# A change to a kernel

A Trainium2 kernel in raw Bass. Each change is traced through the code before it is run; then its result is given, and at the end why.

## The inputs

From the reference program:

~~~python
D_MODEL = 1024
BATCH = 1
SEQ = 512
DEPTH = 4
DEC_BATCH = 1
DEC_SEQ = 32
PAST_LEN = 256
CHUNK = 64
EPS = 1e-6
NEG_INF = -1e30
MIXER_PATTERN = ('gla', 'band_attn', 'rglru')
GLA_HEADS = 4
GLA_DK = D_MODEL // 2 // GLA_HEADS
GLA_DV = D_MODEL // GLA_HEADS
GLA_GATE_RANK = 16
GLA_GATE_TAU = 16.0
GLA_IN = 2 * GLA_HEADS * GLA_DK + 2 * GLA_HEADS * GLA_DV
ATT_HEADS = 16
ATT_DH = D_MODEL // ATT_HEADS
ATT_PREV_CHUNKS = 8
ATT_BAND = ATT_PREV_CHUNKS * CHUNK
ATT_MAX_REL = 128
LRU_WIDTH = ((4 * D_MODEL // 3 + 255) // 256) * 256
LRU_BLOCKS = 16
LRU_BLOCK = LRU_WIDTH // LRU_BLOCKS
CONV_WIDTH = 4
LRU_C = 8.0
D_FF = ((8 * D_MODEL // 3 + 255) // 256) * 256
kernel_name = 'hybrid_streaming_encoder_step'
~~~

The reference program's inputs, by name, type and shape:

~~~text
x_prompt: float32 [1, 512, 1024]
x_sample: float32 [1, 32, 1024]
state_l0_gla: float32 [1, 4, 128, 256]
cache_l1_k: float32 [1, 256, 16, 64]
cache_l1_v: float32 [1, 256, 16, 64]
state_l2_h: float32 [1, 1536]
state_l2_conv: float32 [1, 3, 1536]
state_l3_gla: float32 [1, 4, 128, 256]
l0_norm_mix: float32 [1024]
l0_gla_w_in: float32 [1024, 3072]
l0_gla_w_gate_a: float32 [1024, 16]
l0_gla_w_gate_b: float32 [16, 512]
l0_gla_b_gate: float32 [512]
l0_gla_head_norm: float32 [256]
l0_gla_w_out: float32 [1024, 1024]
l0_norm_ffn: float32 [1024]
l0_ffn_w_in: float32 [1024, 5632]
l0_ffn_w_out: float32 [2816, 1024]
l1_norm_mix: float32 [1024]
l1_att_w_qkv: float32 [1024, 3072]
l1_att_rel_bias: float32 [16, 257]
l1_att_w_out: float32 [1024, 1024]
l1_norm_ffn: float32 [1024]
l1_ffn_w_in: float32 [1024, 5632]
l1_ffn_w_out: float32 [2816, 1024]
l2_norm_mix: float32 [1024]
l2_lru_w_in: float32 [1024, 3072]
l2_lru_conv_w: float32 [4, 1536]
l2_lru_conv_b: float32 [1536]
l2_lru_w_rgate: float32 [16, 96, 96]
l2_lru_b_rgate: float32 [1536]
l2_lru_w_igate: float32 [16, 96, 96]
l2_lru_b_igate: float32 [1536]
l2_lru_lambda: float32 [1536]
l2_lru_w_out: float32 [1536, 1024]
l2_norm_ffn: float32 [1024]
l2_ffn_w_in: float32 [1024, 5632]
l2_ffn_w_out: float32 [2816, 1024]
l3_norm_mix: float32 [1024]
l3_gla_w_in: float32 [1024, 3072]
l3_gla_w_gate_a: float32 [1024, 16]
l3_gla_w_gate_b: float32 [16, 512]
l3_gla_b_gate: float32 [512]
l3_gla_head_norm: float32 [256]
l3_gla_w_out: float32 [1024, 1024]
l3_norm_ffn: float32 [1024]
l3_ffn_w_in: float32 [1024, 5632]
l3_ffn_w_out: float32 [2816, 1024]
final_norm: float32 [1024]
~~~

## The kernel

This version passes the check below. Parts that the changes do not touch are left out, as marked.

~~~python
from contextlib import ExitStack
import concourse.bass as bass
from concourse import mybir
F32 = mybir.dt.float32
F32R = mybir.dt.float32r
U32 = mybir.dt.uint32
ALU = mybir.AluOpType
ACT = mybir.ActivationFunctionType
AX = mybir.AxisListType
ds = bass.ds
P = 128
D_MODEL, SEQ, DEC_SEQ, PAST = 1024, 512, 32, 256
TOK = SEQ + DEC_SEQ
HALF = TOK // 2
XT = D_MODEL // P
EPS = 1e-6
NEG_INF = -1e30
GLA_HEADS, GLA_DK, GLA_DV, GATE_RANK, GATE_TAU = 4, 128, 256, 16, 16.0
GATE_ROWS = 6 * GATE_RANK
CHUNK = 64
NCHUNK = SEQ // P
QT = SEQ // P
VT = GLA_DV // P
ATT_HEADS, ATT_DH, MAX_REL = 16, 64, 128
PAIRS = ATT_HEADS // 2
REL = 2 * MAX_REL + 1
BT_ROW = SEQ + P
CT = PAST // P
# ... lines 29 to 36 stand in the diff
LT = LRU_W // P
GT = 3
NGROUP = LT // GT
CPAD = CONV_W - 1
GATE_TILES = [[(0, 0), (1, 0)], [(0, 1), (1, 1), (2, 1)], [(1, 2), (2, 2)]]
GATE_LIST = [t for row in GATE_TILES for t in row]
GATE_SIDE = {(1, 0): (slice(0, 64), slice(0, 128)), (0, 1): (slice(96, 128), slice(0, 64)),
# ... lines 44 to 65 left out
LRU_ORDER = {lru_x(n): (1, n) for n in range(LT)} | {lru_g(n): (0, n) for n in range(LT)}
# ... lines 67 to 69 left out
KMAX = 12
KQ = XT // 2
# ... lines 72 to 75 left out
VEC_A = [("l0_norm_mix", XT), ("l0_norm_ffn", XT), ("l1_norm_mix", XT), ("l1_norm_ffn", XT),
# ... lines 77 to 79 left out
VEC_B = [("l2_lru_conv_b", LT), ("l2_lru_b_rgate", LT), ("l2_lru_b_igate", LT), ("l2_lru_lambda", LT),
         ("state_l2_h", LT), ("l2_lru_conv_w", CONV_W * LT)]
VEC_C = [("state_l2_conv", CPAD * LT)]
def columns(vectors):
    at, out = 0, {}
# ... lines 85 to 88 left out
COL_A, ROWS_A = columns(VEC_A)
# ... lines 90 to 95 left out
    at, base = 0, {}
# ... lines 97 to 107 left out
        for hf in range(2):
# ... lines 109 to 116 left out
def encoder_step(nc, d, o, layers=4):
# ... lines 118 to 130 left out
    with ctx:
        def sb(name, shape, dt=F32, c=ctx):
            return c.enter_context(nc.sbuf_tensor(name, shape, dt))
        def sem(name):
            return ctx.enter_context(nc.semaphore(name))
        x = sb("x", [P, XT, TOK])
        xg_hi = sb("xg_hi", [P, XT, TOK], F32R)
        xg_lo = sb("xg_lo", [P, XT, TOK], F32R)
        raws = sb("raw", [P, 2 * KMAX, P])
        raw = [raws[:, s * KMAX:(s + 1) * KMAX, :] for s in range(2)]
        w_his, w_los = sb("w_hi", [P, 2 * KMAX + KQ, P], F32R), sb("w_lo", [P, 2 * KMAX + KQ, P], F32R)
        w_hi, w_lo = ([t[:, s * (KMAX + KQ):s * (KMAX + KQ) + KMAX, :] for s in range(2)] for t in (w_his, w_los))
# ... lines 143 to 145 left out
        eps = sb("eps", [P, 1])
        vec_a = sb("vec_a", [P, ROWS_A])
# ... lines 148 to 151 left out
        rms5 = sb("rms5", [P, QT + 1])
        row_sq = sb("row_sq", [P, QT + 1])
        inv5 = sb("inv5", [P, QT + 1])
        rstd = sb("rstd", [P, TOK])
# ... lines 156 to 164 left out
            with ExitStack() as c:
                return make(lambda name, shape, dt=F32: sb(name, shape, dt, c))
# ... lines 167 to 174 stand in the diff
                xq = [sb(f"ffn_xq{n}", [P, 4, HALF], F32, c) for n in range(2)]
                sb("ffn_front1", [P, FH - 4, TOK], F32, c)
                tq = [sb(f"ffn_tq{n}", [P, 4, HALF], F32, c) for n in range(2)]
            b = dict(h_hi=a("h_hi", [P, FH, TOK], F32R), h_lo=a("h_lo", [P, FH, TOK], F32R), y=a("ffn_y", [P, 4, HALF]),
                     t_hi=a("ffn_t_hi", [P, 4, KQ, HALF], F32R), t_lo=a("ffn_t_lo", [P, 4, KQ, HALF], F32R),
                     raw_b=a("ffn_raw_b", [P, 2 * XT, P]), s=a("ffn_w_sums", [P, 4 * KQ, P]), xq=xq, tq=tq)
# ... lines 181 to 228 left out
        ST, FF, GL, AT, LR, EN = (with_region(m) for m in
                                  (make_start, make_ffn, make_gla, make_att, make_lru, make_end))
        slot = [ctx.enter_context(nc.psum_tensor(f"slot{s}", [P, 2, 512], F32)) for s in range(2)]
        aux = [ctx.enter_context(nc.psum_tensor(f"aux{i}", [P, 2, 512], F32)) for i in range(2)]
        A0, A1, A2, A3 = (aux[i // 2][:, i % 2, :] for i in range(4))
        def halves(ap):
            return ap.rearrange("p (a n) -> p a n", a=2)
# ... lines 236 to 244 stand in the diff
        s_mid, s_bm = sem("gla_mid"), sem("gla_b_from_mid")
        s_hi, s_lo, s_mm, s_free = sem("w_hi"), sem("w_lo"), sem("block_done"), sem("block_read")
        s_xt, s_x0, s_xhi, s_xlo = sem("x_turned"), sem("x_start"), sem("xg_hi"), sem("xg_lo")
        s_xsq, s_xad, s_sq = sem("x_square"), sem("square_added"), sem("squares_summed")
        s_st1, s_rms, s_inv, s_st2, s_rstd = (sem(n) for n in ("mean_mm", "rms", "inv_rms", "inv_spread", "inv_ready"))
        s_sg, s_h, s_hhi, s_hlo = sem("ffn_silu"), sem("ffn_h"), sem("h_hi"), sem("h_lo")
        s_rawb, s_ws, s_wh, s_wl, s_pr = (sem("seven_" + n) for n in ("raw_b_in", "w_sums", "w_hi", "w_lo", "product"))
        s_out7, s_dcp, s_tact, s_tdve, s_xd = sem("seven_summed"), sem("seven_d_b_copied"), sem("t_act"), sem("t_dve"), sem("x_from_scaled")
        s_wb, s_gm, s_z, s_abs, s_exp, s_ln, s_mn, s_g, s_b, s_e, s_df, s_ekd = (sem("gla_" + n) for n in (
            "gate_b_in", "gate_mm", "z", "abs", "exp", "ln", "min", "g", "cumsum", "exps", "diff", "exp_kd"))
        s_qe, s_ke, s_kd, s_vtm, s_vte, s_kdm, s_kde, s_atm, s_ate, s_um, s_s, s_om, s_oe, s_sil = (sem("gla_" + n) for n in (
# ... lines 256 to 262 stand in the diff
        s_kc = [sem(f"att_cache_in{c}") for c in range(2)]
        s_btm, s_tm, s_te, s_kvo, s_sm, s_sc, s_p, s_iv, s_pn, s_ptm, s_pte, s_pvm, s_ahi, s_alo = (
            sem("att_" + n) for n in ("bias_masked", "turned", "turned_read", "kv_out", "score_mm",
                                      "score", "prob", "inv_sum", "prob_normed", "prob_turned", "prob_read",
                                      "pv_mm", "y_hi", "y_lo"))
        s_qkh, s_qkl = sem("att_qk_hi"), sem("att_qk_lo")
        s_last, s_lastx = sem("att_last_pair_mm"), sem("att_last_pair_added")
# ... lines 270 to 289 left out
        def turn_bank(t, e):
            return (A3, A2)[e] if t in (2, 3) else A3[:, e * TURN_W[t]:(e + 1) * TURN_W[t]]
        def item(t):
            return (ALL, (t + 1) * P) if t < QT else (SAMPLE, PAST + DEC_SEQ)
        def heads_at(n):
            return [(h, n - GLA_STEPS * h) for h in range(GLA_HEADS) if 0 <= n - GLA_STEPS * h < 3 * GLA_STEPS]
# ... lines 296 to 301 stand in the diff
        def gate_slots(g):
            return {0: (50, 52, 57, 60, 62, 65), NGROUP - 1: (50, 53, 55, 57)}.get(g, (50, 54, 57, 59))
        def gate_bank(g, part, t):
            return aux[part % 2 if t == 1 or not g else t // 2]
        OUTER_BANK = (A1, A2, A3, A1, A0)
# ... lines 307 to 309 left out
        def w3(name):
            return d[name].rearrange("(k p) n -> p k n", p=P)
        def gain(name, m):
            return vec_a[:, ds(m + COL_A[name], 1)]
# ... lines 314 to 348 left out
        def w_raw(at):
            if s_buf[at] == "B":
                return FF["raw_b"], 0, KQ
            return (raws, 0, KMAX) if pair_at(*at) % 2 == 0 else (raws, KMAX, 0)
        def raw4(at, n):
            r, _, rest = w_raw(at)
            return tiles4(r, rest + n * KQ)
        def raw_apart(at):
            r, _, rest = w_raw(at)
# ... lines 358 to 367 stand in the diff
            return at.broadcast_to([P, XT, 3, GATE_RANK])
# ... lines 369 to 380 stand in the diff
                        sp.dma_start(ST["vec_rows"][at:at + rows, v, :], src.rearrange(form, p=P)).then_inc(s_vec, 16)
                        at += rows
# ... lines 383 to 408 left out
            for i in range(layers):
                pre, kind = f"l{i}_", MIXERS[i]
                b0 = base[i, "mix_in"]
                if kind == "gla":
# ... lines 413 to 418 left out
                    def load_state(h):
                        if h:
                            sp.wait_ge(s_om, 2 * (h + 4 * gl))
                        sp.dma_start(s_in[:, :], d[f"state_l{i}_gla"][0, h, :, :]).then_inc(s_sin, 16)
                    def store_states(h):
                        sp.wait_ge(s_s, (h + (4 * gl + 1)) * (NCHUNK + 1))
                        for n, src in zip((2, 3) if gl == 0 else (12, 13), (GL["s"][:, NCHUNK - 1, :], GL["s_out"][:, :])):
                            sp.dma_start(o[n][0, h, :, :], src).then_inc(s_sout, 16)
                    for n in range(1, GLA_BLOCKS):
                        if n < R0:
                            h, j = (n - 1) // 4, (n - 1) % 4
# ... lines 430 to 439 stand in the diff
                            store_states(h)
                            if h < GLA_HEADS - 1:
                                load_state(h + 1)
                elif kind == "att":
                    w = w3(pre + "att_w_qkv")
                    wo_att = w3(pre + "att_w_out")
# ... lines 446 to 460 left out
                    def load_part(n):
# ... lines 462 to 464 left out
                        elif n == 3 * PAIRS + EARLY:
# ... lines 466 to 470 left out
                            load(b0 + n, (b0 + n) % 2, wo_att[:, 0:kt, at:at + P], kt)
# ... lines 472 to 478 stand in the diff
                    for n in range(4, 3 * PAIRS + len(ATT_OUT)):
# ... lines 480 to 484 left out
                else:
                    w = w3(pre + "lru_w_in")
                    for n in range(LRU_BLOCKS):
                        part, tile = LRU_ORDER[n]
# ... lines 489 to 536 left out
            sp.dma_start(y_rows[:, 2:3, :], EN["rows"][:, 2:3, :]).then_inc(s_yo, 16)
            sp.wait_ge(s_ya, 1)
            sp.dma_start(y_rows[:, 3:4, :], EN["rows"][:, 3:4, :]).then_inc(s_yo, 16)
            sp.wait_ge(s_yd, 2)
            sp.dma_start(o[1][0], EN["rows"][SAMPLE, QT, :]).then_inc(s_yo, 16)
            sp.wait_ge(s_yd, 3)
            sp.dma_start(y_rows[:, 0:1, :], EN["rows"][:, 0:1, :]).then_inc(s_yo, 16)
# ... lines 544 to 550 stand in the diff
                if kt is None:
                    return
                act.wait_ge(s_raw[par], (b - par) * 8 + (16 + raw_off[par]))
                if not (isinstance(b, int) and b < 2):
                    act.wait_ge(s_mm, b - 1)
                if kt == "low":
                    act.activation(low_part(par, 0), low_raw(par), ACT.Copy).then_inc(s_hi, 1)
                else:
                    act.activation(w_hi[par][:, 0:kt, :], raw[par][:, 0:kt, :], ACT.Copy).then_inc(s_hi, 1)
            def xg_split(m, norm):
                act.activation(one(xg_hi, m), one(x, m), ACT.Copy, scale=gain(norm, m)).then_inc(s_xhi, 1)
            def x_square(k, m, par, first=False):
# ... lines 563 to 571 left out
                elif m > 2:
                    act.wait_ge(s_xad, m - 2)
                act.activation(sq_x[par][:, :], one(x, m), ACT.Square).then_inc(s_xsq, 1)
            def stat(k):
# ... lines 576 to 619 stand in the diff
                act.wait_ge(s_vc, 4)
# ... lines 621 to 623 left out
                act.activation(lam_t[0][:, :], lam_t[0][:, :], ACT.Exp, scale=-1.0).then_inc(s_le, 1)
            def gla(i, b0):
# ... lines 626 to 677 left out
                def head_rms(h):
# ... lines 679 to 681 left out
                    act.activation(GL["inv"][:, 0:SEQ], A0[:, :], ACT.Sqrt, bias=eps[:, 0:1])
                    act.activation(GL["inv"][:, SEQ:TOK], A1[:, 0:DEC_SEQ], ACT.Sqrt, bias=eps[:, 0:1]).then_inc(s_hrt, 1)
# ... lines 684 to 686 left out
                def y_split(m):
# ... lines 688 to 694 stand in the diff
                    if n == 35:
                        kd_rows(h)
                    if n in (38, 40):
                        v_rows(h, (38, 40).index(n))
                    if n in (58, 62):
                        o_read(h, (58, 62).index(n))
                    if n == 67:
                        head_rms(h)
                if b0:
# ... lines 704 to 713 stand in the diff
                        split(b0 + b + 1, (b0 + b + 1) % 2, XT)
# ... lines 715 to 722 left out
            def attention(i, b0):
                def probs(j, t):
                    z, (rows, w) = j * ITEMS + t, item(t)
                    for e in range(2):
# ... lines 727 to 730 left out
                        act.activation(AT["p"][r][rows, 0:w], AT["sc"][e][rows, 0:w], ACT.Exp, bias=AT["nmax"][rows, r:r + 1],
                                       scale=-1.0, accum_out=AT["tot"][rows, r:r + 1]).then_inc(s_p, 1)
# ... lines 733 to 827 left out
            def lru(i, b0):
# ... lines 829 to 840 left out
                def sigmoids(g, part):
                    w, tiles = gate_parts(g)[part]
# ... lines 843 to 1028 left out
            def t_x(i, q):
# ... lines 1030 to 1035 left out
                act.activation(xq[:, 2:4, :].rearrange("p a n -> p (a n)"), one(x, q + KQ), ACT.Copy,
                               scale=gain(norm, q + KQ)).then_inc(s_tact, 1)
# ... lines 1038 to 1097 left out
            for c, (cols, tiles) in enumerate(END_PARTS):
# ... lines 1099 to 1103 left out
                act.activation(EN["xf"][1][:, cols], one(x, XT - 1, cols), ACT.Copy,
                               scale=gain("final_norm", XT - 1)).then_inc(s_exf, 1)
                act.wait_ge(s_est, c + 1)
                act.activation(rms5[:, tiles[0]:tiles[-1] + 1], A2[:, 480 + tiles[0]:481 + tiles[-1]], ACT.Sqrt,
                               bias=eps[:, 0:1]).then_inc(s_erms, 1)
                act.wait_ge(s_einv, c + 1)
                act.activation(EN["rows"][:, t, 0:END_LAST], EN["rows"][:, t, 0:END_LAST], ACT.Copy, scale=inv5[:, t:t + 1])
                act.wait_ge(s_etn, c + 1)
                act.activation(EN["rows"][:, t, END_LAST:], END_AT[t], ACT.Copy,
                               scale=inv5[:, t:t + 1]).then_inc(s_ya, 1)
            act.wait_ge(s_ya, 2)
# ... lines 1115 to 1122 stand in the diff
            dve.memset(chunk_go[:, :], 1.0).then_inc(s_vk, 1)
            dve.wait_ge(s_vk, 2)
            dve.memset(chunk_go[:, 0:TOK:CHUNK], 0.0)
            dve.memset(eps[:, :], EPS).then_inc(s_vk, 1)
            def split(b, par, kt):
                if kt is None:
                    return
                dve.wait_ge(s_hi, b + 1)
                if kt == "low":
                    dve.tensor_tensor(low_part(par, 1), low_raw(par), low_part(par, 0).bitcast(F32),
                                      ALU.subtract).then_inc(s_lo, 1)
                else:
                    dve.tensor_tensor(w_lo[par][:, 0:kt, :], raw[par][:, 0:kt, :], w_hi[par][:, 0:kt, :].bitcast(F32),
                                      ALU.subtract).then_inc(s_lo, 1)
# ... lines 1137 to 1140 left out
            def xg_split(m, norm, u):
                dve.wait_ge(s_xhi, u + 1)
                dve.scalar_tensor_tensor(one(xg_lo, m), one(x, m), gain(norm, m), one(xg_hi, m).bitcast(F32),
                                         ALU.mult, ALU.subtract).then_inc(s_xlo, 1)
            def read(b, par, dst, rows=P):
                dve.wait_ge(s_mm, b + 1)
                dve.tensor_tensor(halves(dst), slot[par][0:rows, :, 0:HALF], halves(rstd[0:rows, :]),
                                  ALU.mult).then_inc(s_free, 1)
# ... lines 1149 to 1151 left out
            def stat_inv(k):
                dve.wait_ge(s_rms, k + 1)
                dve.reciprocal(inv5[:, :], rms5[:, :]).then_inc(s_inv, 1)
            def stat_take(k, dst):
                dve.wait_ge(s_st2, k + 1)
                dve.tensor_copy(dst[:, 0:SEQ], A3[:, :])
# ... lines 1158 to 1180 stand in the diff
                for v, (dst, rows) in enumerate(((vec_b, ROWS_B), (vec_c, ROWS_C)), 1):
                    dve.tensor_copy(dst[:, :], A0[:, v * P:v * P + rows]).then_inc(s_vc, 1)
            def decays_of_lru():
                e, z, z2, poly, tmp, low = lam_t
# ... lines 1185 to 1214 left out
            def gla(i, b0):
# ... lines 1216 to 1311 left out
                def y_rest(m):
                    dve.wait_ge(s_yhi, gl * XT + m + 1)
# ... lines 1314 to 1320 stand in the diff
                    if n == 28:
# ... lines 1322 to 1335 left out
                    if n in (70, 71):
# ... lines 1337 to 1345 stand in the diff
                    gate_weights()
                    stat_take(stat_of[i, "mix"], rstd)
# ... lines 1348 to 1366 stand in the diff
                    b, k = n // XT + 1, n % XT
# ... lines 1368 to 1380 left out
            def attention(i, b0):
# ... lines 1382 to 1406 left out
                def low_part(j, n):
                    name, cols = QK_COLS[n]
                    dve.wait_ge(s_qkh, 2 * j + n + 1)
                    dve.tensor_tensor(AT[name + "_lo"][:, :], AT[name][j % 2][:, cols], AT[name + "_hi"][:, :].bitcast(F32),
                                      ALU.subtract).then_inc(s_qkl, 1)
# ... lines 1412 to 1843 left out
        def _(pe):
            def turn(out, in_, at=0):
# ... lines 1846 to 1869 stand in the diff
                    turn(A0[:, v * P:v * P + rows], ST["vec_rows"][0:rows, v, :]).then_inc(s_vt, 1)
            def k_step(par, k, kt, hi, lo, k0=0, bank=None):
                for w, a, at in ((w_hi, hi, 0), (w_hi, lo, 1), (w_lo, hi, 2)):
                    for hf in range(2):
# ... lines 1874 to 1883 stand in the diff
            def mm_block(b, par, kt, hi, lo, ready=None, hooks={}, between=None, low=False, bank=None, free=None):
                pe.wait_ge(s_lo, b + 1)
                if not (isinstance(b, int) and b < 2):
                    pe.wait_ge(s_free, b - 1 if free is None else free)
                for k in range(kt):
                    if k in hooks:
                        hooks[k]()
                    if ready:
                        pe.wait_ge(ready[0], ready[1](k))
                    ins = low_step(par, k) if low else k_step(par, k, kt, hi, lo, bank=bank)
                    if k == kt - 1:
                        ins.then_inc(s_mm, 1)
                    if between:
                        between(k)
# ... lines 1898 to 1917 left out
            def stat_spread(k):
                pe.wait_ge(s_inv, k + 1)
                for t in range(QT):
                    turn(A3[:, t * P:(t + 1) * P], inv5[:, t:t + 1].broadcast_to([P, P]))
                turn(A2[:, 0:DEC_SEQ], inv5[SAMPLE, QT:QT + 1].broadcast_to([DEC_SEQ, P]), P - DEC_SEQ).then_inc(s_st2, 1)
            def first_two(i, b0, k, seen, low=False):
                p0 = b0 % 2
# ... lines 1925 to 1950 stand in the diff
                def gate(h):
                    q = h + 4 * gl
# ... lines 1953 to 1960 stand in the diff
                    wb = GL["wb"][:, h * P:(h + 1) * P]
                    pe.matmul(A2[:, 0:HALF], wb, GL["low"][:, 0:HALF], start=True, stop=True)
                    pe.matmul(A3[:, 0:HALF], wb, GL["low"][:, HALF:TOK], start=True, stop=True).then_inc(s_gm, 1)
# ... lines 1964 to 2008 left out
                def out(h, j, t):
# ... lines 2010 to 2020 left out
                    if t:
                        cols = slice(t * P, (t + 1) * P)
# ... lines 2023 to 2025 left out
                def mean_sq(h):
                    pe.wait_ge(s_hp, h + 4 * gl + 1)
# ... lines 2028 to 2034 stand in the diff
                        scores(h)
# ... lines 2036 to 2047 left out
                    if n in (55, 57, 59, 61):
                        m = 2 * (55, 57, 59, 61).index(n)
                        for at in (m, m + 1):
                            out(h, at // QT, at % QT)
# ... lines 2052 to 2058 stand in the diff
                    def step(k):
                        for h, n in heads_at((b - 1) * XT + k):
# ... lines 2061 to 2067 stand in the diff
                    z, (q, k) = j * ITEMS + t, (AT["q"][j % 2], AT["k"][j % 2])
                    if t == 0:
# ... lines 2070 to 2162 left out
                def part(n, between=None):
# ... lines 2164 to 2253 left out
            def last_project(b0, q0):
                for m in range(XT - 1):
                    mm_block(b0 + m, (b0 + m) % 2, FH, FF["h_hi"], FF["h_lo"],
                             ready=(s_hlo, lambda n: q0 + n + 1) if m == 0 else None,
                             between=lambda k: end_turn(m - 1) if m and k == 7 else None)
                b = b0 + XT - 1
                par = b % 2
# ... lines 2261 to 2334 left out
            for i in range(layers):
                if MIXERS[i] == "gla":
                    hi, lo, ready = gla(i, base[i, "mix_in"])
# ... lines 2338 to 2361 left out
        def _(pool):
            pool.memset(ident[:, :], 0.0).then_inc(s_pk, 1)
            pool.memset(ST["tri_f"][:, :], 1.0).then_inc(s_pk, 1)
            pool.memset(ST["bias_rows"][:, :], -1.0).then_inc(s_pk, 1)
# ... lines 2366 to 2368 left out
            pool.affine_select(ST["tri_f"][:, :], ST["tri_f"][:, :], pattern=[[1, P]], compare_op=ALU.is_ge, fill=0.0, base=0,
                               channel_multiplier=-1).then_inc(s_pk, 1)
# ... lines 2371 to 2390 stand in the diff
                    if m > 1:
                        pool.wait_ge(s_xad, m + ((XT - 2) * (k - 1) - 1))
                    pool.tensor_tensor(sq_sum[:, :], sq_sum[:, :], sq_x[par][:, :], ALU.add).then_inc(s_xad, 1)
                for m in range(1, XT - 1):
                    if m == XT - 2:
                        for ready, count in stored:
                            pool.wait_ge(ready, count)
# ... lines 2398 to 2406 stand in the diff
                def keys(h):
# ... lines 2408 to 2416 left out
                def squares(h):
# ... lines 2418 to 2500 left out
~~~

## The check

Each version is built for the chip and then run in the instruction-level simulator with its race detector on. The run must end, and the outputs must be finite and agree with the reference within bounds. A version can fail by a data race, a semaphore race, a deadlock, NaN or inf, wrong values, a read of memory that it has not written, or a refusal by the build. The simulator fills memory that was never written with NaN and refuses most reads of bytes that still belong to an earlier tile.

## Change 1, to the kernel above

~~~diff
--- before.py
+++ after.py
@@ -29,8 +29,10 @@
 ITEMS = QT + 1
 ALL, SAMPLE = slice(0, P), slice(P - DEC_SEQ, P)
 PAIR_STEPS = 3 * XT
-WARM_UP = 8
-SUM_AT, SPREAD_AT = 6, 2
+WARM_UP, FILL = 11, 5
+X_CHUNKS = ((0, 1), (1, 2), (2, 4), (4, 6), (6, 8))
+START_ORDER = "T0 T1 F D0 D1 T2 T3 L0 L1 D2 T4 T5 D3 L2 L3 T6 T7 D4 L4 D5 L5 D6 L6 L7 D7".split()
+SUM_AT, SPREAD_AT, ROOT_AT = 6, 2, 4
 EARLY = 5
 ATT_OUT = [XT - 1] * EARLY + [EARLY] + [XT] * (XT - EARLY)
 LRU_W, LRU_BLK, CONV_W, LRU_C = 1536, 96, 4, 8.0
@@ -167,8 +169,8 @@
         def make_start(a):
             return dict(x_rows=a("x_rows", [P, QT + 1, D_MODEL]), vec_rows=a("vec_rows", [P, 3, P]),
                         bias_rows=a("bias_rows", [ATT_HEADS, BT_ROW]), rel_rev=a("rel_rev", [ATT_HEADS, REL - 1]),
-                        tri_f=a("tri_f", [P, P]), squares=a("x_rows_sq", [P, QT + 1, D_MODEL]),
-                        gain_rows=a("gain_rows", [P, P]))
+                        tri_f=a("tri_f", [P, P]), behind=a("start_behind_gate", [P, 48 * P]), gain_rows=a("gain_rows", [P, P]),
+                        squares=a("x_rows_sq", [P, QT + 1, D_MODEL]), xs=a("x_sample_gain", [P, XT, DEC_SEQ]))
         def make_ffn(a):
             with ExitStack() as c:
                 sb("ffn_front0", [P, FH - 4, TOK], F32, c)
@@ -236,9 +238,10 @@
         def one(t, m, cols=slice(0, TOK), rows=slice(0, P)):
             return t[rows, ds(m, 1), cols].rearrange("p a n -> p (a n)")
         bias_dram = nc.dram_tensor("bias_scratch", (ATT_HEADS, BT_ROW), F32).ap()
-        s_vec, s_rel, s_bs = sem("vec_rows_in"), sem("rel_in"), sem("bias_stored")
-        s_xr, s_g0 = [sem(f"x_rows_in{t}") for t in range(QT + 1)], sem("first_gain_in")
+        s_vec, s_bias = sem("vec_rows_in"), sem("rel_in_and_bias_stored")
+        s_xr, s_xs = [sem(f"x_rows_in{c}") for c in range(len(X_CHUNKS))], sem("x_sample_and_gain_in")
         s_wlo1, s_whi1, s_x0a, s_rsq = sem("w_lo_first"), sem("w_hi_first"), sem("x_start_act"), sem("row_squares")
+        s_raw1, s_xsg, s_lown = sem("raw_first_half_in"), sem("x_sample_parts"), sem("gla_low_scaled")
         s_vk, s_pk = sem("vector_consts"), sem("pool_consts")
         s_vt, s_vc = sem("vectors_turned"), sem("vectors_ready")
         s_raw = [sem(f"raw_in{s}") for s in range(2)]
@@ -256,7 +259,7 @@
             "qe", "ke", "kd", "v_turned", "v_rows", "kd_turned", "kd_rows", "scores", "masked", "outer", "state",
             "o_mm", "o_read", "silu"))
         s_asm = sem("gla_sample_scores")
-        s_wbh, s_wbl, s_lwh, s_lwl = (sem("gla_" + n) for n in ("gate_b_hi", "gate_b_lo", "low_hi", "low_lo"))
+        s_gbh, s_gbl = (sem("gla_" + n) for n in ("gate_b_then_low_hi", "gate_b_then_low_lo"))
         s_at0, s_sin, s_sout, s_hst, s_hrt, s_hn, s_on, s_yv, s_yhi, s_ylo = (sem("gla_" + n) for n in (
             "at_zero", "state_in", "state_out", "head_mean", "head_rms", "head_inv", "o_normed", "y", "y_hi", "y_lo"))
         s_bt = [sem(f"att_bias_in{c}") for c in range(2)]
@@ -296,6 +299,8 @@
         def due(n, first, every):
             return (n - first) // every if n >= first and (n - first) % every == 0 and (n - first) // every < ITEMS else None
         GATE_RING = (A0, A1, A3)
+        def gate_late(i, h):
+            return 6 if i == 0 and h == 0 else 0
         def groups_at(n):
             at = [(g, n + LRU_PERIOD // 2 - LRU_PERIOD * g) for g in range(NGROUP)]
             return [(g, m) for g, m in at if (LRU_PERIOD // 2 if g == 0 else 0) <= m < 3 * LRU_PERIOD]
@@ -358,10 +363,15 @@
             return tiles_apart(r, rest)
         def sum_at(p0):
             return ((0, KQ, 2 * KQ, 3 * KQ), (0, KQ, 3 * KQ, 2 * KQ))[p0]
-        X_BANKS = [slot[m // 2][:, m % 2, :] for m in range(4)] + [A0, A1, A2, A3]
-        X_BY_ACT = (3, 5, 6, 7)
-        def low_part(par, n):
-            at = w_hi[par][:, 0:XT, 0:GATE_ROWS].rearrange("p k (c n) -> p k c n", n=2 * GATE_RANK)
+        X_BANKS = [A0, A1, A2, A3] * 2
+        X_BY_ACT = (2, 5, 7)
+        X_SAMPLE = slot[0][:, 1, :]
+        low_first = w_his[:, XT:2 * XT, 0:GATE_ROWS]
+        def x_copied(m):
+            by_act = len([n for n in X_BY_ACT if n <= m])
+            return m + 1 - by_act, by_act
+        def low_part(par, n, tiles=None):
+            at = (w_hi[par][:, 0:XT, 0:GATE_ROWS] if tiles is None else tiles).rearrange("p k (c n) -> p k c n", n=2 * GATE_RANK)
             return at[:, :, :, n * GATE_RANK:(n + 1) * GATE_RANK]
         def low_raw(par):
             at = raw[par][:, 0, :].rearrange("p (k n) -> p k n", k=XT).unsqueeze(2)
@@ -369,12 +379,22 @@
         block = ctx.enter_context(nc.Block())
         @block.sync
         def _(sp):
-            sp.dma_start(ST["x_rows"][SAMPLE, QT, :], d["x_sample"][0]).then_inc(s_xr[QT], 16)
-            for t in range(QT):
-                sp.dma_start(ST["x_rows"][:, t, :], d["x_prompt"][0, t * P:(t + 1) * P, :]).then_inc(s_xr[t], 16)
-            def load_vectors():
-                for v, vectors in enumerate((VEC_A, VEC_B, VEC_C)):
-                    at = 0
+            def load_x(c):
+                cols = slice(X_CHUNKS[c][0] * P, X_CHUNKS[c][1] * P)
+                sp.dma_start(ST["x_rows"][:, 0:QT, cols],
+                             d["x_prompt"][0].rearrange("(t p) n -> p t n", p=P)[:, :, cols]).then_inc(s_xr[c], 16)
+            w_first = w3("l0_gla_w_in")
+            load_x(0)
+            sp.dma_start(ST["x_rows"][SAMPLE, QT, :], d["x_sample"][0]).then_inc(s_xs, 16)
+            sp.dma_start(raw[1][:, 0:KQ, :], w_first[:, 0:KQ, 0:P]).then_inc(s_raw1, 16)
+            load_x(1)
+            load_x(2)
+            sp.dma_start(raw[1][:, KQ:XT, :], w_first[:, KQ:XT, 0:P]).then_inc(s_raw[1], 16)
+            load_x(3)
+            load_x(4)
+            def load_vectors(which):
+                for v in which:
+                    vectors, at = (VEC_A, VEC_B, VEC_C)[v], 0
                     for name, rows in vectors:
                         src = d[name]
                         form = {1: "(c p) -> c p", 2: "b (c p) -> (b c) p", 3: "a b (c p) -> (a b c) p"}[len(src.shape)]
@@ -430,10 +450,13 @@
                             c = (h * P, (h + GLA_HEADS) * P)[j] if j < 2 else D_MODEL + h * GLA_DV + (j - 2) * P
                         else:
                             c = 2 * D_MODEL + (n - R0) * P
+                        if i == 0 and n == 1:
+                            load_vectors((0,))
+                            continue
                         load(b0 + n, (b0 + n) % 2, w[:, :, c:c + P], XT)
-                        if n == 1:
+                        if n == (1 if i else 2):
                             if i == 0:
-                                load_vectors()
+                                load_vectors((1, 2))
                             load_state(0)
                         if n >= 11 and (n - 11) % 4 == 0:
                             h = (n - 11) // 4
@@ -472,7 +495,7 @@
                     for n in range(3):
                         load_part(n)
                     sp.wait_ge(s_mm, b0 + 1)
-                    sp.wait_ge(s_bs, 16)
+                    sp.wait_ge(s_bias, 32)
                     load_pair(0)
                     load_part(3)
                     load_pair(1)
@@ -544,7 +567,7 @@
             sp.wait_ge(s_yo, 16 * 5)
         @block.scalar
         def _(act):
-            act.dma_start(ST["gain_rows"][P - DEC_SEQ:P - DEC_SEQ + XT, :], d["l0_norm_mix"].rearrange("(c p) -> c p", p=P)).then_inc(s_g0, 16)
+            act.dma_start(ST["gain_rows"][P - DEC_SEQ:P - DEC_SEQ + XT, :], d["l0_norm_mix"].rearrange("(c p) -> c p", p=P)).then_inc(s_xs, 16)
             act.dma_start(raw[0][:, 0, :].rearrange("p (k n) -> p k n", k=XT), w3("l0_gla_w_gate_a")).then_inc(s_raw[0], 16)
             raw_off = [0, 0]
             def split(b, par, kt):
@@ -576,44 +599,48 @@
                 act.wait_ge(s_st1, k)
                 act.activation(rms5[:, :], A2[:, 480:481 + QT], ACT.Sqrt, bias=eps[:, 0:1]).then_inc(s_rms, 1)
             act.wait_ge(s_vk, 3)
+            act.activation(rms5[:, 0:1], eps[:, 0:1], ACT.Sqrt)
             def row_square(t):
                 rows = SAMPLE if t == QT else ALL
-                act.wait_ge(s_xr[t], 16)
+                if t == QT:
+                    act.wait_ge(s_xs, 32)
+                else:
+                    for c in range(len(X_CHUNKS)):
+                        act.wait_ge(s_xr[c], 16)
                 act.activation(ST["squares"][rows, t, :], ST["x_rows"][rows, t, :], ACT.Square,
                                accum_out=row_sq[rows, t:t + 1]).then_inc(s_rsq, 1)
-            for t in (QT, 0, 1):
-                row_square(t)
-            split(0, 0, "low")
-            act.wait_ge(s_vc, 1)
             def first_weights(part):
-                tiles = slice(part * XT // 2, (part + 1) * XT // 2)
-                act.wait_ge(s_raw[1], 16)
+                tiles = slice(part * KQ, (part + 1) * KQ)
+                act.wait_ge((s_raw1, s_raw[1])[part], 16)
                 act.activation(w_hi[1][:, tiles, :], raw[1][:, tiles, :], ACT.Copy).then_inc((s_whi1, s_hi)[part], 1)
             def x_copy(m):
                 act.wait_ge(s_xt, m + 2)
                 act.activation(x[:, m, 0:SEQ], X_BANKS[m], ACT.Copy).then_inc(s_x0a, 1)
             def x_part(m):
-                if m in X_BY_ACT:
-                    act.wait_ge(s_x0a, X_BY_ACT.index(m) + 1)
-                else:
-                    act.wait_ge(s_x0, len([n for n in range(m) if n not in X_BY_ACT]) + 1)
-                xg_split(m, "l0_norm_mix")
+                act.wait_ge(s_xt, m + 2)
+                act.activation(xg_hi[:, m, 0:SEQ], X_BANKS[m], ACT.Copy, scale=gain("l0_norm_mix", m)).then_inc(s_xhi, 1)
+            act.wait_ge(s_vc, 1)
             x_part(0)
             first_weights(0)
+            act.wait_ge(s_xsg, 2)
+            act.activation(xg_hi[:, :, SEQ:TOK], ST["xs"][:, :, :], ACT.Copy).then_inc(s_xsg, 1)
             x_part(1)
-            x_copy(3)
+            act.wait_ge(s_raw[0], 16)
+            act.activation(low_part(0, 0, low_first), low_raw(0), ACT.Copy).then_inc(s_hi, 1)
+            x_part(2)
+            x_copy(2)
+            x_part(3)
             first_weights(1)
-            x_part(2)
-            row_square(2)
-            x_part(3)
+            x_part(4)
+            x_part(5)
             x_copy(5)
-            x_part(4)
-            row_square(3)
-            x_copy(6)
-            x_part(5)
-            x_copy(7)
+            act.wait_ge(s_raw[0], 32)
+            act.activation(w_hi[0][:, 0:XT, :], raw[0][:, 0:XT, :], ACT.Copy).then_inc(s_hi, 1)
             x_part(6)
             x_part(7)
+            x_copy(7)
+            for t in range(QT + 1):
+                row_square(t)
             act.wait_ge(s_rsq, QT + 1)
             act.activation(rms5[:, :], row_sq[:, :], ACT.Sqrt, bias=eps[:, 0:1], scale=1.0 / D_MODEL).then_inc(s_rms, 1)
             def decay_abs():
@@ -688,7 +715,7 @@
                     act.wait_ge(s_yv, gl * XT + m + 1)
                     act.activation(GL["y_hi"][:, m, :], GL["yv"][:, :], ACT.Copy).then_inc(s_yhi, 1)
                 def head_step(h, n):
-                    if n == 11:
+                    if n == 11 + gate_late(i, h):
                         gate(h)
                     if n == 26:
                         decays(h)
@@ -704,10 +731,13 @@
                     split(b0 + 1, (b0 + 1) % 2, XT)
                     stat(stat_of[i, "mix"])
                 act.wait_ge(s_wb, 96 * (gl + 1))
-                act.activation(GL["wb"][:, :], GL["wb_in"], ACT.Copy).then_inc(s_wbh, 1)
-                split(b0 + 2, b0 % 2, XT)
-                act.wait_ge(s_free, b0 + 1)
-                act.activation(GL["low"][:, :], GL["low_in"], ACT.Copy).then_inc(s_lwh, 1)
+                act.activation(GL["wb"][:, :], GL["wb_in"], ACT.Copy).then_inc(s_gbh, 1)
+                if b0:
+                    split(b0 + 2, b0 % 2, XT)
+                    act.wait_ge(s_free, b0 + 1)
+                else:
+                    act.wait_ge(s_lown, 1)
+                act.activation(GL["low"][:, :], GL["low_in"], ACT.Copy).then_inc(s_gbh, 1)
                 for n in range(XT, XT * (GLA_BLOCKS - 1)):
                     b, k = n // XT + 1, n % XT
                     if k == 1:
@@ -1115,8 +1145,7 @@
             act.dma_start(y_rows[:, 1:2, :], EN["rows"][:, 1:2, :]).then_inc(s_yo, 16)
         @block.vector
         def _(dve):
-            dve.memset(w_lo[0][:, 0, :].bitcast(F32), 0.0)
-            dve.memset(w_lo[1][:, 0:4, :].bitcast(F32), 0.0).then_inc(s_vk, 1)
+            dve.memset(w_lo[0][:, 0:3, :].bitcast(F32), 0.0).then_inc(s_vk, 1)
             dve.memset(mean_x[:, :], 1.0 / D_MODEL)
             dve.memset(row_sq[:, :], 1.0)
             dve.memset(mean_h[:, :], 1.0 / GLA_DV)
@@ -1158,23 +1187,46 @@
                 dve.tensor_copy(dst[:, SEQ:TOK], A2[:, 0:DEC_SEQ]).then_inc(s_rstd, 1)
                 dve.wait_ge(s_rstd, k + 1)
             dve.wait_ge(s_xt, 1)
-            dve.tensor_copy(x[:, :, SEQ:TOK], A3[:, 0:XT * DEC_SEQ].rearrange("p (m n) -> p m n", n=DEC_SEQ))
-            dve.tensor_copy(vec_a[:, 0:XT], A3[:, XT * DEC_SEQ:XT * DEC_SEQ + XT]).then_inc(s_vc, 1)
+            dve.tensor_copy(vec_a[:, 0:XT], X_SAMPLE[:, XT * DEC_SEQ:XT * DEC_SEQ + XT]).then_inc(s_vc, 1)
+            dve.tensor_copy(x[:, :, SEQ:TOK], X_SAMPLE[:, 0:XT * DEC_SEQ].rearrange("p (m n) -> p m n", n=DEC_SEQ)).then_inc(s_xsg, 1)
+            dve.wait_ge(s_vc, 1)
+            dve.wait_ge(s_xsg, 1)
+            dve.tensor_tensor(ST["xs"][:, :, :], x[:, :, SEQ:TOK],
+                              vec_a[:, 0:XT].unsqueeze(2).broadcast_to([P, XT, DEC_SEQ]), ALU.mult).then_inc(s_xsg, 1)
             def x_copy(m):
                 dve.wait_ge(s_xt, m + 2)
                 dve.tensor_copy(x[:, m, 0:SEQ], X_BANKS[m]).then_inc(s_x0, 1)
             def x_rest(m):
-                xg_split(m, "l0_norm_mix", m)
+                dve.wait_ge(s_xhi, m + 1)
+                dve.scalar_tensor_tensor(xg_lo[:, m, 0:SEQ], X_BANKS[m], gain("l0_norm_mix", m), xg_hi[:, m, 0:SEQ].bitcast(F32),
+                                         ALU.mult, ALU.subtract).then_inc(s_xlo, 1)
+            def first_weights(part):
+                tiles = slice(part * KQ, (part + 1) * KQ)
+                dve.wait_ge((s_whi1, s_hi)[part], part + 1)
+                dve.tensor_tensor(w_lo[1][:, tiles, :], raw[1][:, tiles, :], w_hi[1][:, tiles, :].bitcast(F32),
+                                  ALU.subtract).then_inc((s_wlo1, s_lo)[part], 1)
             x_copy(0)
-            split(0, 0, "low")
+            x_rest(0)
+            first_weights(0)
+            dve.wait_ge(s_xsg, 3)
+            dve.tensor_tensor(xg_lo[:, :, SEQ:TOK], ST["xs"][:, :, :], xg_hi[:, :, SEQ:TOK].bitcast(F32),
+                              ALU.subtract).then_inc(s_wlo1, 1)
+            x_rest(1)
+            dve.wait_ge(s_hi, 1)
+            dve.tensor_tensor(low_part(0, 1, low_first), low_raw(0), low_part(0, 0, low_first).bitcast(F32),
+                              ALU.subtract).then_inc(s_lo, 1)
             x_copy(1)
-            x_rest(0)
-            x_copy(2)
-            x_rest(1)
             x_rest(2)
+            x_rest(3)
+            x_copy(3)
+            first_weights(1)
+            x_rest(4)
+            x_rest(5)
             x_copy(4)
-            for m in range(3, XT):
-                x_rest(m)
+            split(2, 0, XT)
+            x_rest(6)
+            x_rest(7)
+            x_copy(6)
             def take_vectors():
                 dve.wait_ge(s_vt, 3)
                 dve.tensor_copy(vec_a[:, XT:ROWS_A], A0[:, XT:ROWS_A]).then_inc(s_vc, 1)
@@ -1314,7 +1366,7 @@
                     dve.tensor_tensor(GL["y_lo"][:, m, :], GL["yv"][:, :], GL["y_hi"][:, m, :].bitcast(F32),
                                       ALU.subtract).then_inc(s_ylo, 1)
                 def head_step(h, n):
-                    if n == 10:
+                    if n == 10 + gate_late(i, h):
                         gate_in(h)
                     if n == 22:
                         cumsum(h)
@@ -1337,9 +1389,9 @@
                         o_norm(h, n - 70)
                 mid, end = slice(2 * GATE_RANK, 4 * GATE_RANK), slice(4 * GATE_RANK, GATE_ROWS)
                 def gate_weights():
-                    dve.wait_ge(s_wbh, gl + 1)
+                    dve.wait_ge(s_gbh, 2 * gl + 1)
                     dve.tensor_tensor(GL["wb"][end, :], GL["wb_in"][end, :], GL["wb"][end, :].bitcast(F32),
-                                      ALU.subtract).then_inc(s_wbl, 1)
+                                      ALU.subtract).then_inc(s_gbl, 1)
                 if b0:
                     split(b0 + 1, (b0 + 1) % 2, XT)
                     stat_inv(stat_of[i, "mix"])
@@ -1348,19 +1400,18 @@
                     read(b0, b0 % 2, GL["low_in"], GATE_ROWS)
                     split(b0 + 2, b0 % 2, XT)
                 else:
+                    dve.wait_ge(s_mm, 1)
+                    dve.tensor_copy(halves(GL["low_in"]), slot[0][0:GATE_ROWS, :, 0:HALF]).then_inc(s_free, 1)
+                    take_vectors()
                     stat_inv(0)
                     gate_weights()
-                    dve.wait_ge(s_hi, 3)
-                    dve.wait_ge(s_wlo1, 2)
-                    dve.tensor_tensor(w_lo[0][:, 0:XT, :], raw[0][:, 0:XT, :], w_hi[0][:, 0:XT, :].bitcast(F32),
-                                      ALU.subtract).then_inc(s_lo, 2)
                     stat_take(0, rstd)
-                    read(0, 0, GL["low_in"], GATE_ROWS)
-                    take_vectors()
-                dve.wait_ge(s_lwh, gl + 1)
+                    dve.wait_ge(s_free, 1)
+                    dve.tensor_tensor(GL["low_in"], GL["low_in"], rstd[0:GATE_ROWS, :], ALU.mult).then_inc(s_lown, 1)
+                dve.wait_ge(s_gbh, 2 * gl + 2)
                 dve.tensor_tensor(GL["low"][mid, :], GL["low_in"][mid, :], GL["low"][mid, :].bitcast(F32),
-                                  ALU.subtract).then_inc(s_lwl, 1)
-                dve.wait_ge(s_bs, 16)
+                                  ALU.subtract).then_inc(s_gbl, 1)
+                dve.wait_ge(s_bias, 32)
                 dve.memset(GL["at"][:, :, :], 0.0)
                 dve.memset(GL["at_s"][:, :], 0.0).then_inc(s_at0, 1)
                 for n in range(XT, XT * (GLA_BLOCKS - 1)):
@@ -1846,24 +1897,29 @@
                 rows = slice(at, at + in_.shape[0])
                 return pe.transpose(out, in_, ident[rows, rows])
             pe.wait_ge(s_vk, 1)
-            zeros = w_lo[1][:, 0:4, :].rearrange("p k n -> p (k n)")
-            for n in range(WARM_UP):
-                pe.matmul(X_BANKS[n % 4][:, 0:HALF], w_lo[0][:, 0, :], zeros[:, 0:HALF], start=True, stop=True)
+            zeros = w_lo[0][:, 0:3, :].rearrange("p k n -> p (k n)")
+            def keep_warm(count):
+                for _ in range(count):
+                    pe.matmul(slot[0][:, 0, 0:HALF], w_lo[0][:, 0, :], zeros[:, 0:HALF], start=True, stop=True)
+            keep_warm(WARM_UP)
             pe.wait_ge(s_pk, 4)
-            pe.wait_ge(s_g0, 16)
-            turn(A3[:, XT * DEC_SEQ:XT * DEC_SEQ + XT], ST["gain_rows"][P - DEC_SEQ:P - DEC_SEQ + XT, :], P - DEC_SEQ)
-            pe.wait_ge(s_xr[QT], 16)
+            pe.wait_ge(s_xs, 32)
+            turn(X_SAMPLE[:, XT * DEC_SEQ:XT * DEC_SEQ + XT], ST["gain_rows"][P - DEC_SEQ:P - DEC_SEQ + XT, :], P - DEC_SEQ)
             for m in range(XT):
-                ins = turn(A3[:, m * DEC_SEQ:(m + 1) * DEC_SEQ], ST["x_rows"][SAMPLE, QT, m * P:(m + 1) * P], P - DEC_SEQ)
+                ins = turn(X_SAMPLE[:, m * DEC_SEQ:(m + 1) * DEC_SEQ], ST["x_rows"][SAMPLE, QT, m * P:(m + 1) * P], P - DEC_SEQ)
             ins.then_inc(s_xt, 1)
-            for t in range(QT):
-                pe.wait_ge(s_xr[t], 16)
-                for m in range(XT):
-                    if t == 0 and m == XT - 1:
-                        pe.wait_ge(s_vc, 1)
+            def turn_x(m):
+                chunk = [c for c, (k0, k1) in enumerate(X_CHUNKS) if k0 <= m < k1][0]
+                pe.wait_ge(s_xr[chunk], 16)
+                if m >= 4:
+                    by_dve, by_act = x_copied(m - 4)
+                    pe.wait_ge(s_xlo, m - 3)
+                    pe.wait_ge(s_x0, by_dve)
+                    if by_act:
+                        pe.wait_ge(s_x0a, by_act)
+                for t in range(QT):
                     ins = turn(X_BANKS[m][:, t * P:(t + 1) * P], ST["x_rows"][:, t, m * P:(m + 1) * P])
-                    if t == QT - 1:
-                        ins.then_inc(s_xt, 1)
+                ins.then_inc(s_xt, 1)
             def turn_vectors():
                 pe.wait_ge(s_vec, 16 * (len(VEC_A) + len(VEC_B) + len(VEC_C)))
                 for v, rows in enumerate((ROWS_A, ROWS_B, ROWS_C)):
@@ -1874,10 +1930,11 @@
                         ins = pe.matmul((slot[par] if bank is None else bank)[:, hf, 0:HALF], w[par][:, k, :], a[:, k0 + k, hf * HALF:(hf + 1) * HALF],
                                         start=(k == 0 and at == 0), stop=(k == kt - 1 and at == 2))
                 return ins
-            def low_step(par, k):
+            def low_step(par, k, tiles=None):
                 for a in (xg_hi, xg_lo):
                     for hf in range(2):
-                        ins = pe.matmul(slot[par][0:GATE_ROWS, hf, 0:HALF], w_hi[par][:, k, 0:GATE_ROWS],
+                        ins = pe.matmul(slot[par][0:GATE_ROWS, hf, 0:HALF],
+                                        w_hi[par][:, k, 0:GATE_ROWS] if tiles is None else tiles[:, k, :],
                                         a[:, k, hf * HALF:(hf + 1) * HALF], start=(k == 0 and a is xg_hi),
                                         stop=(k == XT - 1 and a is xg_lo))
                 return ins
@@ -1925,26 +1982,33 @@
                 hooks = {SUM_AT: lambda: stat_sum(k, mean_x)}
                 mm_block(b0, p0, XT, xg_hi, xg_lo, ready=(s_xlo, lambda n: seen + n + 1), hooks=hooks, low=low)
                 mm_block(b0 + 1, 1 - p0, XT, xg_hi, xg_lo, hooks={SPREAD_AT: lambda: stat_spread(k)})
-            def first_pair(b0):
-                pe.wait_ge(s_lo, 1)
-                pe.wait_ge(s_x0, 2)
-                for k in range(XT):
-                    pe.wait_ge(s_xlo, k + 1)
-                    ins = low_step(b0 % 2, k)
-                    if k == XT - 1:
-                        ins.then_inc(s_mm, 1)
-                        pe.wait_ge(s_x0a, len(X_BY_ACT))
-                        stat_spread(0)
-                    if k == 1:
-                        pe.wait_ge(s_wlo1, 1)
-                        pe.wait_ge(s_x0, 3)
-                        pe.wait_ge(s_x0a, 1)
-                        k_step((b0 + 1) % 2, 0, XT, xg_hi, xg_lo)
-                    if k == XT // 2:
-                        pe.wait_ge(s_wlo1, 2)
-                    if 0 < k < XT - 1:
-                        k_step((b0 + 1) % 2, k, XT, xg_hi, xg_lo)
-                k_step((b0 + 1) % 2, XT - 1, XT, xg_hi, xg_lo).then_inc(s_mm, 1)
+            def first_pair():
+                for name in START_ORDER:
+                    k = int(name[1:] or 0)
+                    if name[0] == "T":
+                        turn_x(k)
+                    elif name[0] == "F":
+                        keep_warm(FILL)
+                    elif name[0] == "D":
+                        pe.wait_ge(s_xlo, k + 1)
+                        if k == 0:
+                            pe.wait_ge(s_wlo1, 2)
+                        if k == KQ:
+                            pe.wait_ge(s_lo, 2)
+                        ins = k_step(1, k, XT, xg_hi, xg_lo)
+                        if k == XT - 1:
+                            ins.then_inc(s_mm, 1)
+                    else:
+                        pe.wait_ge(s_xlo, k + 1)
+                        if k == 0:
+                            pe.wait_ge(s_vc, 1)
+                            pe.wait_ge(s_xsg, 1)
+                            pe.wait_ge(s_lo, 1)
+                        ins = low_step(0, k, low_first)
+                        if k == XT - 1:
+                            ins.then_inc(s_mm, 1)
+                pe.wait_ge(s_x0, XT - len(X_BY_ACT))
+                pe.wait_ge(s_x0a, len(X_BY_ACT))
                 turn_vectors()
             def gla(i, b0):
                 gl = gla_no[i]
@@ -1953,8 +2017,7 @@
                     if h == 0:
                         if i == 0:
                             pe.wait_ge(s_vc, 4)
-                        pe.wait_ge(s_wbl, gl + 1)
-                        pe.wait_ge(s_lwl, gl + 1)
+                        pe.wait_ge(s_gbl, 2 * gl + 2)
                     else:
                         pe.wait_ge(s_ate, 2 * q)
                         pe.wait_ge(s_vte, 2 * q)
@@ -2028,7 +2091,7 @@
                     pe.matmul(A0[:, :], mean_h[:, :], GL["sq0"][:, 0:SEQ], start=True, stop=True)
                     pe.matmul(A1[:, 0:DEC_SEQ], mean_h[:, :], GL["sq0"][:, SEQ:TOK], start=True, stop=True).then_inc(s_hst, 1)
                 def head_step(h, n):
-                    if n == 9:
+                    if n == 9 + gate_late(i, h):
                         gate(h)
                     if n == 34:
                         turn_kd(h)
@@ -2052,7 +2115,7 @@
                     if n == 66:
                         mean_sq(h)
                 if i == 0:
-                    first_pair(b0)
+                    first_pair()
                 else:
                     first_two(i, b0, stat_of[i, "mix"], XT * 2 * i, low=True)
                 def steps(b):
@@ -2061,7 +2124,8 @@
                             head_step(h, n)
                     return step
                 for b in range(2, GLA_BLOCKS):
-                    mm_block(b0 + b, (b0 + b) % 2, XT, xg_hi, xg_lo, between=steps(b))
+                    mm_block(b0 + b, (b0 + b) % 2, XT, xg_hi, xg_lo, between=steps(b),
+                             hooks={ROOT_AT: lambda: stat_spread(0)} if i == 0 and b == 2 else {})
                 return GL["y_hi"], GL["y_lo"], (s_ylo, lambda n: gl * XT + n + 1)
             def attention(i, b0):
                 def scores(j, t):
@@ -2371,20 +2435,14 @@
             pool.wait_ge(s_pk, 5)
             pool.tensor_copy(tri[:, :], ST["tri_f"][:, :]).then_inc(s_pk, 1)
             flat = SEQ - 1 - MAX_REL
-            pool.dma_start(ST["rel_rev"][:, :], d["rel_rev"][:, 0:REL - 1]).then_inc(s_rel, 16)
-            pool.wait_ge(s_rel, 16)
+            pool.dma_start(ST["rel_rev"][:, :], d["rel_rev"][:, 0:REL - 1]).then_inc(s_bias, 16)
+            pool.wait_ge(s_bias, 16)
             pool.tensor_scalar(ST["bias_rows"][:, 0:flat], ST["bias_rows"][:, 0:flat], ST["rel_rev"][:, 0:1], None, ALU.mult)
             pool.tensor_scalar(ST["bias_rows"][:, flat:flat + REL - 1], ST["rel_rev"][:, :], -1.0, None,
                                ALU.mult).then_inc(s_pk, 1)
             pool.wait_ge(s_pk, 7)
-            pool.dma_start(bias_dram, ST["bias_rows"][:, :]).then_inc(s_bs, 16)
-            pool.wait_ge(s_xt, 1)
-            for part, (ready, count) in enumerate(((s_whi1, 1), (s_hi, 2))):
-                tiles = slice(part * XT // 2, (part + 1) * XT // 2)
-                pool.wait_ge(ready, count)
-                pool.tensor_tensor(w_lo[1][:, tiles, :], raw[1][:, tiles, :], w_hi[1][:, tiles, :].bitcast(F32),
-                                   ALU.subtract).then_inc(s_wlo1, 1)
-            pool.wait_ge(s_bs, 16)
+            pool.dma_start(bias_dram, ST["bias_rows"][:, :]).then_inc(s_bias, 16)
+            pool.wait_ge(s_bias, 32)
             def x_norm_sum(k, stored=()):
                 def add(m, par):
                     pool.wait_ge(s_xsq, m + (XT * (k - 1) + 1))
@@ -2398,9 +2456,7 @@
                     add(m, m % 2)
             def gla(i, b0):
                 gl = gla_no[i]
-                if i == 0:
-                    pool.wait_ge(s_rsq, QT + 1)
-                else:
+                if i:
                     pool.wait_ge(s_mm, b0)
                 for n in range(6):
                     pool.dma_start(GL["wb_in"][n * GATE_RANK:(n + 1) * GATE_RANK, :], d[f"l{i}_gla_w_gate_b"]).then_inc(s_wb, 16)
~~~

### Trace

1. Hunks in order.
- Constants: WARM_UP=11, FILL=5, five X_CHUNKS, START_ORDER, ROOT_AT.
- make_start gains `behind` (24 KiB per partition) and `xs`; `squares` and `gain_rows` move.
- Semaphores: `s_bias` replaces `s_rel`/`s_bs`; `s_xs`, `s_raw1`, `s_xsg`, `s_lown`, `s_gbh`, `s_gbl` are new.
- gate_late delays the first gate by 6 steps.
- X_BANKS becomes A0..A3 twice; X_SAMPLE is slot[0] bank 1; low_first is tiles 8..15 of w_his.
- sync: x loads by column chunk, block 1 weights in two halves, vectors in two calls.
- scalar/vector: start sequence rewritten; low_in copied raw, then scaled.
- tensor: first_pair follows START_ORDER; stat_spread(0) becomes a hook of block 2.
- gpsimd: w_lo[1] splits and the `s_rsq` wait removed.

2. DMA semaphores. `s_xs` takes 16 from the sync queue and 16 from the scalar queue; its waits are for 32, the full count, so partial completions of either cannot pass them. `s_bias` gets its second 16 only from a DMA issued after `pool.wait_ge(s_bias, 16)`, so that 16 means one finished load. The Trainium skill's DMA page warns of two in-flight transfers sharing a count; neither use has that fault. `s_raw1` and `s_raw[1]` are apart for the two halves.

3. Block 1 source. The skipped n=1 load would have had c=0; `w_first[:, 0:KQ, 0:P]` and the KQ:XT half cover the same columns. `s_raw[1]` reaches 16, so block 3 still expects (3-1)*8+16=32. For raw[0], low gives 16 and block 2 gives 32, matching `act.wait_ge(s_raw[0], 32)`.

4. Does low_first overlap live weights? w_hi[0] begins at tile 0 and block 2 uses 0..7; w_hi[1] begins at 16. Tiles 8..15 are disjoint from both, so writing w_hi[0] before the low block ends is safe. Shape: 96 = 3*32, and slices of 16 give [P,8,3,16], matching low_raw.

5. Weight counts. ACT raises `s_hi` to 1 (low), 2 (second half), 3 (block 2). DVE raises `s_lo` to 1, 2, 3 in the same order. D4 waits for 2, L0 for 1, and mm_block(2) for b+1=3. `s_wlo1` is 1 after the first half and 2 after the xg_lo sample columns; D0 waits for 2. The old `then_inc(s_lo, 2)` is replaced by two single increments.

6. Warm-up reads. zeros is w_lo[0][:, 0:3], 384 columns against HALF=272, memset under `s_vk` 1. Could split(2,0) overwrite w_lo[0] while F reads it? split(2) follows x_rest(5), which needs `s_xhi` 6, hence T5 on PE, after F. Matmuls finish in program order, so that closes.

7. slot[0]. F writes bank 0; X_SAMPLE is in bank 1. L0 writes both, after `s_vc` 1 and `s_xsg` 1, the two DVE reads of X_SAMPLE. The next writer, block 2, waits for `s_free` 1, raised by the low_in copy.

8. Bank reuse. T4 refills A0: x_copied(0)=(1,0), so it waits `s_xlo` 1 and `s_x0` 1. T6: x_copied(2)=(2,1), `s_xlo` 3, `s_x0a` 1. T7: (3,1), `s_xlo` 4, `s_x0` 3. `s_xlo` m+1 implies ACT's x_part(m), since x_rest waits for it. DVE copies 0,1,3,4,6 and ACT 2,5,7, in the counted order. Before turn_vectors PE waits 5 and 3, and D7 already waited `s_xlo` 8.

9. Deadlock in START_ORDER? D0 needs T0 and the sample chain: `s_xsg` 1, 2 from DVE, 3 from ACT. D1 needs T1, issued earlier. L0 needs `s_hi` 1, after x_part(1). D2 needs T2; D3 needs T3. D4 needs first_weights(1), after x_part(3). D6 needs x_rest(6), behind split(2), which needs raw[0] at 32. The load function's waits are left out; reuse of raw[0] needs the low split, `s_lo` 1, reached before L0. No printed cycle appears.

10. Statistics. row_square waits all five chunks. ACT raises `s_rms`; DVE then does low copy, take_vectors (`s_vt`, sent before block 2), stat_inv, gate_weights, stat_take. PE issues stat_spread(0) at k=4 of block 2; gate(0) comes at n=15, which is k=7 of the same block, so spread precedes the gate wait `s_gbl` 2. A2/A3 are read by stat_take before `s_lown`, then `s_gbh` 2, then `s_gbl` 2. DVE and ACT gate steps become 16 and 17, before cumsum at 22.

11. Two gla layers: `s_gbh` values 1,2 then 3,4 match 2*gl+1 and 2*gl+2; `s_gbl` has the same pattern.

12. Region aliasing. Pool no longer waits for `s_rsq` before writing wb_in, and low_in is written before the row squares end. Old x_rows through tri_f ended at 26112 bytes and squares lay at 26112..46592; `behind` now covers 26112..50688. squares and xs lie above it. What else of GL lies above is left out. The region stays about 71 KiB, under FFN's two 47 KiB h tensors.

13. Simultaneous reads. ACT x_part(0) and DVE x_copy(0) both read bank A0 after `s_xt` 2, with no order between them; likewise x_copy(2) and x_rest(2). The Trainium skill's PSUM page says two engines on one bank and quadrant collide on silicon, reads included. Both are reads of unchanged bytes, so values and byte ordering stay sound; only a bank checker that counts read pairs would object. The printed lines do not show whether the check does, so this stays an open risk.

14. Engine legality: x_rest takes one PSUM tensor plus SBUF, legal. The early Sqrt writes rms5[:,0:1]; ACT is FIFO and waits its later `s_rsq` before the full write.

15. Weighing: counts, bank reuse and order close. The riskiest new access is T4's overwrite of A0, closed by `pe.wait_ge(s_xlo, m - 3)` with `s_x0`. Remaining risks are read pairs on one bank (B) and unseen aliasing. A pass is expected.

Verdict before the run: it passes the check (chance of passing: 74 in 100).

### Result

The version failed with a data race.

~~~text
PsumBankConflict: PSUM bank conflict (core 0): Activation READ(aux0) and the earlier DVE READ(aux0) both use PSUM bank 4, partitions 0-31, and nothing orders them: the earlier instruction is DVE instruction #11 and engine Activation is only synchronized with DVE instructions through #8.
Prior Instruction I-5437 : DVE TensorCopy wait:S[x_turned]>=2 out=[dt.float32@x_set:[[4352, 128], [1, 512]]] in=[dt.float32@aux0_set:[[1024, 128], [1, 512]]]  update:S[x_start]++1
Current Instruction I-1166 : ACT Activation wait:S[x_turned]>=2 out=[dt.float32r@xg_hi_set:[[4352, 128], [1, 512]]] in=[dt.float32@aux0_set:[[1024, 128], [1, 512]], 0, dt.float32@vec_a_set:[[84, 128], [1, 1]], 0] func=ActivationFunctionType.Copy  update:S[xg_hi]++1
~~~

## Trying a fix

Step 13 found it: I-5437 is DVE `x_copy(0)`, I-1166 is ACT `x_part(0)`, both on `x_turned` 2 and bank 4. `x_rest(m)` must precede every copy. Besides its `x_copy(2)`, ACT's `x_copy(5)` and `x_copy(7)` race `x_rest` alike.

~~~diff
--- before.py
+++ after.py
@@ -616,4 +616,5 @@
             def x_copy(m):
                 act.wait_ge(s_xt, m + 2)
+                act.wait_ge(s_xlo, m + 1)
                 act.activation(x[:, m, 0:SEQ], X_BANKS[m], ACT.Copy).then_inc(s_x0a, 1)
             def x_part(m):
@@ -1206,6 +1207,6 @@
                 dve.tensor_tensor(w_lo[1][:, tiles, :], raw[1][:, tiles, :], w_hi[1][:, tiles, :].bitcast(F32),
                                   ALU.subtract).then_inc((s_wlo1, s_lo)[part], 1)
+            x_rest(0)
             x_copy(0)
-            x_rest(0)
             first_weights(0)
             dve.wait_ge(s_xsg, 3)
~~~

Each bank is now read by `x_part(m)`, then `x_rest(m)`, then the copy; `s_xhi`, `s_xlo` and queue order give that sequence. No count changes. The new ACT waits for `s_xlo` 3, 6 and 8 need only ACT work already issued and T2, T5 and T7, so no cycle appears. T4 to T7 still wait for both readers. What remains is the unseen aliasing of `wb_in` and `low_in` with the start region. Chance of passing: 82 in 100.

The patched version passed the check.

The run confirms that ordering the two readers of each bank ends the conflict; the patched version was not run on a chip. The patch cures the fault and gives up the overlap of ACT's copies with `x_rest`. The message names only the pair on tile 0; the races on tiles 2, 5 and 7 follow from the printed waits, and no run tested either hunk alone. "`x_rest(m)` must precede every copy" is too strong: for tiles 2, 5 and 7, `x_rest` waiting on `s_x0a` would order the same reads.

## Why change 1 failed

Rule, from the PSUM page: two engines on one bank and quadrant must be ordered, two reads included. Before the change ACT's `x_part` read `x` in SBUF, after `s_x0` or `s_x0a`, so no second reader met the copy in PSUM. A run on the chip could go wrong: that page measures overlapping ScalarE and VectorE reads raising `PSUM_COLLISION`, with wrong data mostly returned. Whether these two overlap in time was not run.

The trace in hindsight. Step 13 had the pair and the missing order, then excused it because both are "reads of unchanged bytes". That assumed that a collision does harm only when one side is a write. The PSUM page, which the step itself cites, says that colliding readers mostly get wrong data, so "values and byte ordering stay sound" is false on a chip. Step 15's claim that "order" closes is false for these readers: it weighed as a risk a missing order that the printed waits make certain, and only the check's treatment of read pairs was open. Step 8's counts hold, but they order the refill of a bank and not its two readers.

Step 12's "two 47 KiB h tensors" is false: `last_project` passes FH as the tile count into `w_hi[par]`, which has KMAX = 12 tiles, so one h tensor is at most 12 * 544 * 4 = 26112 bytes. The slip does not bear on the fault.

To carry over. When a change makes a second engine read a PSUM bank directly instead of an SBUF copy, check that a semaphore orders the two readers of that bank and quadrant, even when neither writes.
